# A change to a kernel

A Trainium2 kernel in raw Bass. Each change is traced through the code before it is run; then its result is given, and at the end why.

## The inputs

From the reference program:

~~~python
D_MODEL = 1024
BATCH = 1
SEQ = 1024
DEPTH = 1
N_HEADS = 8
HEAD_DIM = 64
ATT_WIDTH = N_HEADS * HEAD_DIM
PATTERNS = ((128, 1), (512, 4), (2048, 16))
SSM_GROUPS = 16
SSM_GROUP_CH = 16
SSM_WIDTH = SSM_GROUPS * SSM_GROUP_CH
SSM_STATE = 64
D_FF = 2048
CONV_W = 3
IN_WIDTH = 3 * ATT_WIDTH + SSM_WIDTH + 2 * D_MODEL
EPS = 1e-6
NEG_INF = -1e30
CHUNK = 128
A_GROUPS = 8
A_WIDTH = 512
A_HEAD = A_WIDTH // A_GROUPS
B_WIDTH = 512
CONV_WIDTH = 3
C_WIDTH = 512
POOL_WINDOWS = (2, 4, 8, 16)
C_GROUP = C_WIDTH // len(POOL_WINDOWS)
IN_TOTAL = 3 * A_WIDTH + 4 * B_WIDTH + 2 * C_WIDTH + 3 * D_MODEL
RMS_EPS = 1e-6
LN_EPS = 1e-5
_first_inputs = second_inputs
_narrow_inputs = second_inputs
_drawn_inputs = setup_inputs
def setup_inputs(seed=0):
    out = dict(first_inputs(seed))
    for name, value in second_inputs(seed + 1).items():
        if name != "x":
            out[name + "_2"] = value
    return out
def setup_inputs(seed=0):
    import zlib
    import numpy as np
    out = dict(_drawn_inputs(seed))
    spreads = {}
    factors = {'g_mix': 8.0,
     'b_gate': 8.0,
     'a_re': 64.0,
     'a_im': 46.8,
     'log_dt': 55.544,
     'b_re': 64.0,
     'b_im': 57.88,
     'c_re': 64.0,
     'c_im': 58.752,
     'b_glu': 8.0,
     'g_ffn': 5.034,
     'b_conv': 7.328}
    for name, (base, spread) in spreads.items():
        noise = np.random.default_rng([zlib.crc32(name.encode()), seed]).standard_normal(out[name].shape)
        drawn = base * np.exp(spread * noise) if base else spread * noise
        out[name] = __import__('jax').numpy.asarray(drawn.astype(out[name].dtype))
    for name, factor in factors.items():
        out[name] = (out[name] * factor).astype(out[name].dtype)
    return out
~~~

## The kernel

This version passes the check below. Parts that the changes do not touch are left out, as marked.

~~~python
from contextlib import ExitStack, contextmanager
import numpy as np
import concourse.bass as bass
from concourse import mybir
ACT = mybir.ActivationFunctionType
ALU = mybir.AluOpType
F32 = mybir.dt.float32
F32R = mybir.dt.float32r
P = 128
T = 1024
D = 1024
KD = D // P
HALF = 512
NB = 256
HEADS, HD = 8, 64
ATT = HEADS * HD
KA = ATT // P
SSM = 256
# ... lines 19 to 26 stand in the diff
K2 = W2 // P
QB = T // P
WINDOWS = (2, 4, 8, 16)
RMS_EPS, LN_EPS = 1e-6, 1e-5
TWO_PI_PARTS = (6.28125, 4058 / 2**21, 2 * np.pi - 6.28125 - 4058 / 2**21)
ROUND = 1.5 * 2**23
MASKED = -1e30
N_US, N_GATE, N_QKV, N_PROJ, N_OUT, N_FFN = 0, 1, 9, 15, 19, 23
# ... lines 35 to 40 stand in the diff
              conv_b_2=4)
ROWS_B = dict(w_conv=48, g_final=8, norm_g_2=8, conv_w_2=12, pool_scale_2=4)
def places(rows):
    at, out = 0, {}
    for name, n in rows.items():
        out[name] = at
# ... lines 47 to 54 stand in the diff
    def __call__(self, ins):
        ins.then_inc(self.sem, 1)
# ... lines 57 to 59 left out
    def loop(self, trips, per):
        start = self.base + self.n
        with self.eng.Fori(0, trips) as i:
            self.base, self.n = i * per + start, 0
            yield i
            assert self.n == per, (self.n, per)
        self.base, self.n = start + trips * per, 0
def constants():
    p, x = np.arange(P)[:, None], np.arange(T)[None, :]
    delta = p + (T - P) - x
    count = ((delta >= 0) & (delta <= 128)).astype(np.float64)
# ... lines 71 to 87 stand in the diff
    ctx = ExitStack()
    with ctx:
        base = -(-nc.sbuf_base // 32) * 32
        kib = 1024
        def at(name, shape, offset, dt=F32):
            return nc.alloc_sbuf_tensor_at(name, shape, dt, offset=base + offset)
# ... lines 94 to 101 left out
        CONST = 144 * kib
        spot = [CONST]
        def keep(name, shape, dt=F32):
            n = int(np.prod(shape[1:])) * 4
            t = at(name, shape, spot[0], dt)
            spot[0] += -(-n // 32) * 32
            return t
        ident = keep("ident", [P, P])
        ones = keep("ones", [P, P])
        cols_a = keep("cols_a", [P, P])
        cols_b = keep("cols_b", [P, P])
        mod = keep("mod", [P, 48])
        eps_rms = keep("eps_rms", [P, 1])
# ... lines 115 to 131 stand in the diff
        ln_g = keep("ln_g", [P, W2])
        ln_b = keep("ln_b", [P, W2])
        bs_row = keep("bs_row", [P, K2, P])
        w_pool = keep("w_pool", [P, 4, P])
        inv = keep("inv", [P, 4, 16])
        bn = keep("bn", [P, QB, 6])
        bn_mv = keep("bn_mv", [P, QB, 2])
        ln_rstd = keep("ln_rstd", [P, QB])
# ... lines 140 to 146 stand in the diff
        h_t = at("h_t", [P, KD, T], 160 * kib)
        ada_w = at("ada_w", [P, N_ADA_EARLY, KD, NB], 0)
# ... lines 149 to 155 left out
        nrm = at("nrm", [P, 2, T], 104 * kib)
# ... lines 157 to 169 stand in the diff
        k_ll = at("k_ll", [P, 2, T], 16 * kib, F32R)
# ... lines 171 to 173 left out
        bias = at("bias", [P, 2, T], 52 * kib)
# ... lines 175 to 181 left out
        ys_h = at("ys_h", [P, 2, T], 168 * kib, F32R)
        ys_l = at("ys_l", [P, 2, T], 176 * kib, F32R)
# ... lines 184 to 201 left out
        tiles = [(hh, qb) for hh in range(2) for long in range(QB - 1, QB // 2 - 1, -1) for qb in (long, QB - 1 - long)]
        NT = len(tiles)
        STAGED = 7
        ps = ctx.enter_context(nc.psum_tensor("ps", [P, 4, T], F32))
# ... lines 206 to 215 stand in the diff
            ah_ready a_ready xb_read bc_read bz_read bg_read bp_ready bh_ready b_ready xc_read pooled
            pool_done cz_read cp_ready ch_ready sa_ready pa_read sb_ready pb_read mb_ready sc_ready pc_read
            mc_ready m2_high m2_ready s5_in dt_ready lrdt_ready angle_ready turn_ready mod2_ready passed
# ... lines 219 to 223 left out
        gate_out, gate_back = pair("gate_out"), pair("gate_back")
        h_back, x2_back, row_out = pair("h_back"), pair("x2_back"), pair("row_out")
        ada0_in, x2_out = pair("ada0_in", N_ADA_EARLY // 2), pair("x2_out")
        at_a, n_a = places(ROWS_A)
        at_b, n_b = places(ROWS_B)
        assert n_a == P
        def col_a(name, j=0, n=1):
            return cols_a[:, at_a[name] + j:at_a[name] + j + n]
# ... lines 232 to 236 left out
        def slot(i):
            return ps[:, i, :]
# ... lines 239 to 261 left out
                sp.sem_inc(s["passed"], 1)
# ... lines 263 to 280 left out
                    sp.sem_inc(s["passed"], 1)
# ... lines 282 to 323 left out
                        sp.sem_inc(s["passed"], 1)
# ... lines 325 to 385 left out
            def split(n, k, landed, before=None, kc=KD, landed_ssm=None, place=None):
                src = raw[:, k] if place is None else place
                pool.wait_ge(w_in_[k], landed)
                if landed_ssm:
                    pool.wait_ge(ws_in[k], landed_ssm)
                if before is not None:
                    pool.wait_ge(s["gemm"], before)
                pool.sem_inc(s["passed"], 1)
                for half, done in enumerate((s["w_half"], s["w_split"])):
                    c = slice(half * kc // 2, (half + 1) * kc // 2)
                    nc.gpsimd.tensor_scalar(w_h[:, k, c, :], src[:, c, :], 1.0, None, ALU.mult).then_inc(s["w_high"], 1)
                    pool.wait_ge(s["w_high"], 2 * n + half + 1)
                    nc.gpsimd.tensor_tensor(w_l[:, k, c, :], src[:, c, :],
                                            w_h[:, k, c, :].bitcast(F32), ALU.subtract).then_inc(done, 1)
# ... lines 400 to 411 left out
            stage_step = Steps(pool, s["staged"])
# ... lines 413 to 451 left out
        def _(pe):
# ... lines 453 to 465 left out
            def product_pair(slots, k, kc, high, low, ready, base=0):
                for c in range(kc):
                    pe.wait_ge(ready, base + (c + 1))
                    for cg in range(2):
                        for th in range(2):
                            tok = slice(HALF * th, HALF * th + HALF)
                            for p, (w, x) in enumerate(((w_h, high), (w_h, low), (w_l, high))):
                                last = nc.tensor.matmul(slot(slots[cg])[:, tok], w[:, k, c, P * cg:P * cg + P], x[:, c, tok],
                                                        start=(c == 0 and p == 0), stop=(c == kc - 1 and p == 2),
                                                        skip_group_check=True)
                        if c == kc - 1:
                            last.then_inc(s["gemm"], 1)
            def rows_chunk(dst, k, t0, t, c):
                tok = slice((t0 + t) * P, (t0 + t + 1) * P)
                for p, (w, x) in enumerate(((w_h, act_h), (w_h, act_l), (w_l, act_h))):
                    last = nc.tensor.matmul(dst[:, NB * t:NB * t + NB], x[:, c, tok], w[:, k, c, :],
                                            start=(c == 0 and p == 0), stop=(c == KD - 1 and p == 2),
                                            skip_group_check=True)
                return last
            def product_rows(dst, k, t0):
                for t in range(4):
                    for c in range(KD):
                        last = rows_chunk(dst, k, t0, t, c)
# ... lines 489 to 536 stand in the diff
            nc.tensor.transpose(slot(0)[:, P:P + n_b], rows[0:n_b, 1, :], ident[0:n_b, 0:n_b]).then_inc(s["colt"], 1)
# ... lines 538 to 571 left out
            def ada_columns(i):
# ... lines 573 to 576 left out
                for b in (2 * i, 2 * i + 1):
                    dst = slot(2)[:, 2 * b:2 * b + 2]
# ... lines 579 to 591 left out
            for i in range(SUMMED, N_ADA_EARLY // 2):
# ... lines 593 to 613 stand in the diff
                    split_done(2 * i + N_QKV + b)
                    for cg in range(2):
                        if b:
                            pe.wait_ge(s["qkv_read"], AHEAD + 4 * i + cg + 1)
                        else:
                            pe.wait_ge(s["qkv_read"], AHEAD + 4 * i)
                        product(slot(cg), 1 - b, cg, KD, act_h, act_l).then_inc(s["gemm"], 1)
            for b in range(2):
                split_done(N_QKV + 4 + b)
                for h in range(2):
                    pe.wait_ge(s["qkv_read"], AHEAD + 8 + 2 * b + h - 1)
                    product_rows(slot(h), 1 - b, 4 * h).then_inc(s["gemm"], 1)
            pe.wait_ge(s["yg_ready"], 2)
            for o in range(2):
                for th in range(2):
                    tok = slice(HALF * th, HALF * th + HALF)
# ... lines 630 to 832 left out
            for p in range(2):
# ... lines 834 to 841 left out
                for cg in range(2):
                    c = 2 * p + cg
                    pe.wait_ge(s["pooled"], c + 1)
                    for th in range(2):
                        tok = slice(HALF * th, HALF * th + HALF)
# ... lines 847 to 858 left out
            pe.wait_ge(s["y_ready"], AHEAD + KD)
            for t in range(QB):
                if t >= 4:
                    pe.wait_ge(s["orow"], t - 3)
                for c in range(KD):
                    last = nc.tensor.transpose(slot(t % 4)[:, P * c:P * c + P], y_t[:, c, P * t:P * t + P], ident[:])
                last.then_inc(s["otr2"], 1)
        @block.scalar
# ... lines 867 to 878 stand in the diff
                                  a["log_dt"][0].rearrange("(t g) -> g t", g=2)[g].partition_broadcast(NSTATE))\
                       .then_inc(s["s5_in"], 16)
            act.dma_start(w_glu[:], a["w_glu"][0].rearrange("(k p) n -> p k n", p=P)).then_inc(s["s5_in"], 16)
            act.wait_ge(s["colt_read"], 1)
            A.activation(c_act[:], col_a("c", 0, KD), ACT.Silu).then_inc(s["c_ready"], 1)
# ... lines 884 to 890 stand in the diff
            def squares(k, ready, ahead=0):
                for c in range(KD):
                    if k == 0:
                        act.wait_ge(s["tr"], c + 1)
                        A.activation(h_t[:, c, :], slot(c % 4), ACT.Copy).then_inc(s["h_ready"], 1)
# ... lines 896 to 921 left out
            act.wait_ge(s["h_out"], 16)
# ... lines 923 to 961 stand in the diff
                    act.wait_ge(s["gemm"], 2 * i + units_before(N_QKV) + b + 1)
                    A.activation(qk[:, bass.ds(2 * i + b, 1), :].rearrange("p a n -> p (a n)"), slot(b), ACT.Copy)\
                     .then_inc(s["qkv_read"], 1)
            for b in range(2):
                for h in range(2):
                    act.wait_ge(s["gemm"], units_before(N_QKV + 4 + b) + h + 1)
                    A.activation(v_tok[:, 4 * h:4 * h + 4, NB * b:NB * b + NB],
                                 slot(h).rearrange("p (t n) -> p t n", t=4), ACT.Copy).then_inc(s["qkv_read"], 1)
            act.wait_ge(s["qkv_read"], AHEAD + 12)
# ... lines 971 to 1010 left out
            act.wait_ge(s["staged"], 4 * STAGED - 4)
            act.dma_start(proj_raw[:, 0:KA, :], weights("w_proj_att", slice(0, NB), k=KA)).then_inc(w_in_[1], 16)
            act.dma_start(proj_raw[:, KA:KA + 2, :], weights("w_proj_ssm", slice(0, NB), k=2)).then_inc(ws_in[1], 16)
            heads(HEADS // 2 - 1, True)
# ... lines 1015 to 1021 stand in the diff
                A.activation(in2_h[:, c, :], slot(c), ACT.Copy).then_inc(s["oh_ready"], 1)
            with act.Fori(0, 2) as i:
# ... lines 1024 to 1031 left out
            with act.Fori(0, 4) as q:
                for p in range(2):
                    for cg in range(2):
# ... lines 1035 to 1040 left out
                        A.activation(conv[:, cg, :], slot(cg), ACT.Identity,
                                     scale=cols_b[:, bass.ds(4 * q + (at_b["w_conv"] + c), 1)],
# ... lines 1043 to 1151 left out
        def _(dve):
# ... lines 1153 to 1158 left out
            ldt, dt, lrdt, ang, abr, abi, nr, den_, rcp, fr, fi, t0, t1 = (par[:, i, :] for i in range(13))
# ... lines 1160 to 1170 left out
                step(v.scalar_tensor_tensor(rest, turns, -part, rest, ALU.mult, ALU.add))
            step(v.tensor_scalar(rest, rest, 3.1415925, -3.1415925, ALU.min, ALU.max))
# ... lines 1173 to 1181 stand in the diff
            step(v.tensor_tensor(den_, den_, t0, ALU.add))
            step(v.reciprocal(rcp, den_))
            for dst, x, y, op in ((fr, nr, abi, ALU.add), (fi, abi, nr, ALU.subtract)):
# ... lines 1185 to 1224 left out
            def norm(nu, g, shift, rstd):
# ... lines 1226 to 1230 left out
                for c in range(KD):
                    dve.wait_ge(s["hi_ready"], KD * nu + c + 1)
                    high = act_h[:, c, :].bitcast(F32)
                    if shift is None:
                        ins = v.tensor_tensor(act_l[:, c, :], nrm[:, c % 2, :], high, ALU.subtract)
                    else:
                        ins = v.scalar_tensor_tensor(act_l[:, c, :], nrm[:, c % 2, :], shift(c), high, ALU.add, ALU.subtract)
# ... lines 1238 to 1249 left out
            dve.wait_ge(s["mod_ready"], 1)
# ... lines 1251 to 1328 stand in the diff
                                            log8[:, keys], ALU.mult, ALU.add))
            def smallest(p, t):
                e, qb = tiles[t % NT]
                n = (qb + 1) * P
                dve.wait_ge(s["s_ready"], NT * p + t + 1)
                if t >= 3:
                    if t % 2:
                        dve.wait_ge(s["pt0"], AHEAD + NT * p + t - 3)
                    else:
                        dve.wait_ge(s["pt1"], QB * p + (t - 4) // 2 + 1)
                dve.sem_inc(s["passed"], 1)
# ... lines 1340 to 1387 left out
            for o in range(2):
                dve.wait_ge(s["sig_ready"], 2)
                v.tensor_tensor(yg[:, o, :], yg[:, o, :], gate_st[:, o, :], ALU.mult).then_inc(s["y_gated"], 1)
# ... lines 1391 to 1397 left out
            v.scalar_tensor_tensor(gain[:, 1], mod[:, 4 * KD:5 * KD], 1.0, col_a("g_ffn", 0, KD), ALU.add, ALU.mult)\
# ... lines 1399 to 1405 stand in the diff
            dve.wait_ge(s["ys_ready"], 2)
            with step.loop(2, 4) as i:
                for b in range(2):
                    for cg in range(2):
                        c = 2 * b + cg
                        dve.wait_ge(gate_back[cg], 64 * i + 32 * (b + 1))
                        dve.wait_ge(s["gemm"], 8 * i + units_before(N_PROJ) + 4 * b + 2 * cg + 2)
                        step(v.tensor_tensor(mix[:, 0, :], slot(2 * cg), gate_in[:, cg, 0, :], ALU.mult))
                        v.tensor_tensor(mix[:, 1, :], slot(2 * cg + 1), gate_in[:, cg, 1, :], ALU.mult)\
                         .then_inc(s["proj_read"], 1)
# ... lines 1416 to 1616 left out
                v.tensor_tensor(br[:, cg, :], br[:, cg, :], slot(2 + cg), ALU.mult).then_inc(s["pc_read"], 1)
                dve.wait_ge(s["pc_read"], AHEAD + c + 1)
                v.tensor_tensor(merged[:, c, :], merged[:, c, :], br[:, cg, :], ALU.add).then_inc(s["mc_ready"], 1)
# ... lines 1620 to 1624 left out
                v.tensor_tensor(y_t[:, c, :], y_t[:, c, :], slot(c % 4), ALU.add).then_inc(s["y_ready"], 1)
# ... lines 1626 to 1645 left out
~~~

## The check

Each version is built for the chip and then run in the instruction-level simulator with its race detector on. The run must end, and the outputs must be finite and agree with the reference within bounds. A version can fail by a data race, a semaphore race, a deadlock, NaN or inf, wrong values, a read of memory that it has not written, or a refusal by the build. The simulator fills memory that was never written with NaN and refuses most reads of bytes that still belong to an earlier tile. The race detector takes semaphore waits and drains, with what follows from them, as order. Queue order serves between TensorE's matmuls and transposes, except in the row-tile case below; on another engine it does not order a compute instruction's write after an earlier compute instruction's read, whatever the distance. It also counts as data races, when nothing orders them, two engines on one PSUM bank and 32-partition quadrant, reads included; two matmuls from different row tiles of one tiling mode into one bank and quadrant; and two Pool instructions in which different Q7 cores both read or both write the same 16 partitions, the cores being counted from each operand's start partition. A wait on an engine's compute instruction covers its earlier compute instructions. Most reads of SBUF or PSUM bytes last written under another tensor's name are refused, padding included.

## Change 1, to the kernel above

~~~diff
--- before.py
+++ after.py
@@ -19,8 +19,9 @@
 GROUPS, GCH, NSTATE = 16, 16, 64
 STILES = GROUPS * NSTATE // P
 LOGT = 10
-LOGS = 6
-SHORT = 2**LOGS
+CHUNK = 8
+NCH = T // CHUNK
+LOGC = 3
 FF = 2048
 CONV = 3
 W2 = 512
@@ -35,6 +36,9 @@
 N_V2, N_A, N_GA, N_B, N_GB, N_C, N_GC, N_WO, N_END = 55, 57, 61, 69, 77, 85, 89, 97, 101
 N_ADA_EARLY, N_ADA = 8, 24
 SUMMED = 2
+S5_PE = dict(cct_done=1, drive_done=2, taps_done=4, bu_ready=5, local_done=7, y_done=8)
+S5_DVE = dict(zeros_ready=1, krylov_ready=2, ct_ready=4, read_out_ready=5, bu_read=6, x_ready=8, y_read=9)
+S5_ACT = dict(drive_ready=1, taps_ready=3, yc_ready=4)
 def units_before(n):
     return 2 * n if n <= N_PROJ else 30 + 4 * (n - N_PROJ) if n <= N_OUT else 2 * n + 8
 ROWS_A = dict(b_ada=48, g_mix=8, b_gate=16, g_ffn=8, b_conv=16, c=8, a_re=8, a_im=8, d_skip=2, b_glu=2,
@@ -47,8 +51,8 @@
         at += n
     return out, at
 AHEAD = 1
-RAISED = """gate_read bu_read qkv_read o_ready proj_read out_read down_read y_ready pv f_ready pa_read
-    pb_read pc_read mb_ready mc_ready bct_done y_done sa_ready sb_ready sc_ready pt0 sm_ready""".split()
+RAISED = """gate_read qkv_read o_ready proj_read out_read down_read y_ready pv f_ready pa_read
+    pb_read pc_read mb_ready mc_ready sa_ready sb_ready sc_ready pt0 sm_ready""".split()
 class Steps:
     def __init__(self, eng, sem):
         self.eng, self.sem, self.base, self.n = eng, sem, 0, 0
@@ -71,17 +75,11 @@
     count += (delta >= 0) & (delta <= 512) & (delta % 4 == 0)
     count += (delta >= 0) & (delta <= 2048) & (delta % 16 == 0)
     log8 = np.where(count > 0, 8 * np.log(np.maximum(count, 1)), MASKED)
-    ch, st = np.arange(P)[None, None, :], np.arange(P)[:, None, None]
-    k = np.arange(4)[None, :, None]
-    mask_b = (ch // GCH == 2 * k + st // NSTATE)
-    mask_c = mask_b.transpose(2, 1, 0)
     inv = np.stack([1.0 / np.minimum(np.arange(1, 17), w) for w in WINDOWS])
     return dict(
         k_ident=np.eye(P, dtype=np.float32),
         k_delta=np.ascontiguousarray(delta, np.float32),
         k_log8=np.ascontiguousarray(log8, np.float32),
-        k_mask_b=np.ascontiguousarray(mask_b, np.float32),
-        k_mask_c=np.ascontiguousarray(mask_c, np.float32),
         k_inv=np.ascontiguousarray(np.broadcast_to(inv[None], (P, 4, 16)), np.float32),
     )
 def build(nc, a, out):
@@ -115,17 +113,15 @@
         gain = keep("gain", [P, 2, KD])
         c_act = keep("c_act", [P, KD])
         late = spot[0]
-        mask_b = keep("mask_b", [P, 4, P])
-        mask_c = keep("mask_c", [P, 4, P])
         bb = keep("bb", [P, 2, STILES, GCH])
-        cc = keep("cc", [P, 2, 2, NSTATE])
-        mag = keep("mag", [P, STILES])
+        cc = keep("cc", [P, 2, 2, 2, NSTATE])
+        ct = keep("ct", [P, 3, STILES, GCH])
+        mag = keep("mag", [P, STILES, LOGC + 1])
         turn = keep("turn", [P, 2, STILES, LOGT])
-        cur = keep("cur", [P, 2, 4, LOGT])
-        cmag = keep("cmag", [P, 4])
-        bct_place = spot[0]
-        bct = keep("bct", [P, 2, 4, P])
+        step_turn = keep("step_turn", [P, 2, STILES, LOGC + 1])
+        power = keep("power", [P, 2, STILES, CHUNK + 1])
         w_glu = keep("w_glu", [P, 2, SSM])
+        prep = keep("prep", [P, 4, STILES, LOGT])
         assert spot[0] <= 160 * kib, spot[0] / kib
         spot[0] = late
         wst = keep("wst", [P, 8, P])
@@ -140,7 +136,6 @@
         assert spot[0] <= 160 * kib, spot[0] / kib
         x_tok = at("x_tok", [P, QB, D], 96 * kib)
         rows = at("rows", [P, 2, P], 200 * kib)
-        prep = at("prep", [P, 4, STILES, LOGT], bct_place)
         b_in = at("b_in", [P, 2, STILES, GCH], 201 * kib)
         prep2 = at("prep2", [P, STILES, GCH], 202 * kib + 512)
         par = at("par", [P, 13, STILES], 202 * kib)
@@ -157,13 +152,21 @@
         rstd2 = at("rstd2", [P, 2, T], 112 * kib)
         qk = at("qk", [P, 2 * KA, T], 96 * kib)
         s5 = at("s5", [P, 8, T], 96 * kib)
-        turns0 = at("turns0", [P, 2, STILES, SHORT], 203 * kib)
-        part0 = at("part0", [P, 2, 2, STILES, SHORT // 2], 96 * kib)
+        spin = at("spin", [P, 2, STILES, NCH], 96 * kib)
+        part0 = at("part0", [P, 2, 2, STILES, NCH // 2], 104 * kib)
+        u_c = at("u_c", [P, GROUPS, NCH], 120 * kib)
+        krylov = at("krylov", [P, 2, STILES, CHUNK, GCH], 168 * kib)
+        drive = at("drive", [P, STILES, 2, P], 176 * kib)
+        read_out = at("read_out", [P, 2, STILES, CHUNK, GCH], 168 * kib)
+        y_c = at("y_c", [P, GROUPS, NCH], 176 * kib)
+        toep = at("toep", [P, GROUPS, P], 160 * kib)
+        taps_s = at("taps_s", [P, GROUPS, GCH], 200 * kib)
+        zeros = at("zeros", [P, 2, (CHUNK - 1) * GCH], 201 * kib)
+        decay = at("decay", [P, STILES, NCH], 203 * kib)
         yg = at("yg", [P, 2, T], 160 * kib)
         v_tok = at("v_tok", [P, QB, ATT], 168 * kib)
         us = at("us", [P, 2, T], 184 * kib)
         gate_st = at("gate_st", [P, 2, T], 192 * kib)
-        bc = at("bc", [P, 4, P], 200 * kib)
         o_tok = at("o_tok", [P, QB, ATT], 184 * kib)
         q2 = at("q2", [P, 2, T], 0, F32R)
         k_hh = at("k_hh", [P, 2, T], 8 * kib, F32R)
@@ -206,10 +209,12 @@
         gates_d = nc.dram_tensor("gates_scratch", [2 * KD, P, T], F32).ap()
         h_d = nc.dram_tensor("h_scratch", [KD, P, T], F32).ap()
         x2_d = nc.dram_tensor("x2_scratch", [KD, P, T], F32).ap()
+        us_d = nc.dram_tensor("us_scratch", [2, P, T], F32).ap()
+        ys_d = nc.dram_tensor("ys_scratch", [2, P, T], F32).ap()
+        taps_d = nc.dram_tensor("taps_scratch", [GROUPS, GCH, 2 * CHUNK - 1, GCH], F32).ap()
         names = """vec_in const_in x_in late_in attn_in g_row_in dve act colt colt_read c_ready consts_ready tr
             h_ready h_out ada_done mod_ready mod_read sq_ready sq_used std_ready rstd_ready t_ready hi_ready
-            u_ready w_high w_half w_split gemm us_ready gate_read bc_ready bct_done bct_copied bu_ready bu_read
-            x_ready y_done y_read yg_ready qkv_read glu_done sig_ready ys_ready staged s_ready sm_ready
+            u_ready w_high w_half w_split gemm us_ready gate_read s5_pe s5_dve s5_act s5_store u_in s5_load yg_ready qkv_read glu_done sig_ready ys_ready staged s_ready sm_ready
             p_ready pt0 pt1 ptc0 ptc1 pv o_ready otr oh_ready ot_ready ysh proj_read mix_ready mh_ready
             merged_ready out_read acc_ready silu_ready a_read v_read fh_ready f_ready down_read x2_ready
             sums_ready ada_summed gate_half ada_row row_copied ptshort k0_ready ms2_ready diag_ready rstd2_ready wst_done wst_ready wst_masked v2_read vn_ready au_read sg_done sg_read az_read ap_ready
@@ -489,48 +494,65 @@
                 return last
             def split_done(n):
                 pe.wait_ge(s["w_split"], n + 1)
-            def gate_unit(ch, t, cg):
+            def gate_unit(j):
+                t, cg = j // 2, j % 2
                 if cg == 0:
-                    split_done(4 * ch + N_GATE + t)
-                j = 2 * t + cg
+                    split_done(N_GATE + t)
                 for th in range(2):
-                    if j:
-                        pe.wait_ge(s["gate_read"], AHEAD + 16 * ch + 2 * j + th - 1)
-                    else:
-                        pe.wait_ge(s["gate_read"], AHEAD + 16 * ch)
+                    pe.wait_ge(s["gate_read"], AHEAD + (2 * j + th - 1 if j else 0))
                     product_half(slot(0), (N_GATE + t) % 2, cg, KD, act_h, act_l, th)\
                         .then_inc(s["gemm"] if th else s["gate_half"], 1)
-            def s5_matrices(ch, t):
-                pe.wait_ge(s["bc_ready"], 4 * ch + t + 1)
-                if t:
-                    pe.wait_ge(s["bu_read"], AHEAD + 8 * ch + 2 * t - 1)
-                else:
-                    pe.wait_ge(s["bu_read"], AHEAD + 8 * ch)
-                for m in range(4):
-                    last = nc.tensor.transpose(slot(1)[:, P * m:P * m + P], bc[:, m, :], ident[:])
-                last.then_inc(s["bct_done"], 1)
-            def s5_in(ch, t):
-                pe.wait_ge(s["bct_copied"], 4 * ch + t + 1)
-                if t:
-                    pe.wait_ge(s["bu_read"], AHEAD + 8 * ch + 2 * t)
+            def group_rows(g):
+                return slice(NSTATE * (g % 2), NSTATE * (g % 2) + NSTATE)
+            def s5_columns():
                 for m in range(2):
-                    for th in range(2):
-                        tok = HALF * th
-                        last = nc.tensor.matmul(slot(1 + m)[:, tok:tok + HALF], bct[:, t % 2, m, :],
-                                                us[:, bass.ds(ch, 1), tok:tok + HALF].rearrange("p a n -> p (a n)"),
-                                                start=True, stop=True)
-                    last.then_inc(s["bu_ready"], 1)
-            def s5_out(ch, t):
-                pe.wait_ge(s["x_ready"], 4 * ch + t + 1)
-                if t == 0:
-                    pe.wait_ge(s["y_read"], ch)
-                for th in range(2):
-                    tok = slice(HALF * th, HALF * th + HALF)
+                    for h in range(2):
+                        last = nc.tensor.transpose(slot(3)[:, P * (2 * m + h):P * (2 * m + h) + P],
+                                                   cc[:, m, h].rearrange("p a n -> p (a n)"), ident[:])
+                last.then_inc(s["s5_pe"], 1)
+            def s5_matrices():
+                pe.wait_ge(s["s5_dve"], S5_DVE["krylov_ready"] + 1)
+                for j in range(STILES):
                     for m in range(2):
-                        last = nc.tensor.matmul(slot(3)[:, tok], bct[:, t % 2, 2 + m, :], s5[:, 6 + m, tok],
-                                                start=(t == 0 and m == 0), stop=(t == 3 and m == 1),
-                                                skip_group_check=True)
-                last.then_inc(s["y_done"], 1)
+                        last = nc.tensor.transpose(slot(1 + j // 4)[:, P * (2 * (j % 4) + m):P * (2 * (j % 4) + m) + P],
+                                                   krylov[:, m, j].rearrange("p t c -> p (t c)"), ident[:])
+                    if j % 4 == 3:
+                        last.then_inc(s["s5_pe"], 1)
+                pe.wait_ge(s["s5_dve"], S5_DVE["ct_ready"])
+                for g in range(GROUPS):
+                    for m in range(2):
+                        last = nc.tensor.matmul(slot(3)[:, GCH * g:GCH * g + GCH],
+                                                krylov[group_rows(g), m, g // 2].rearrange("p t c -> p (t c)"),
+                                                ct[group_rows(g), 2 * m, g // 2, :], start=(m == 0), stop=(m == 1))
+                last.then_inc(s["s5_pe"], 1)
+            def s5_in():
+                pe.wait_ge(s["s5_act"], S5_ACT["drive_ready"] + 1)
+                pe.wait_ge(s["u_in"], 16 * CHUNK)
+                for m in range(2):
+                    for g in range(GROUPS):
+                        j = g // 2
+                        last = nc.tensor.matmul(slot(1 + m)[group_rows(g), NCH * j:NCH * j + NCH],
+                                                drive[:, j, m, group_rows(g)], u_c[:, g, :], start=True, stop=True)
+                    last.then_inc(s["s5_pe"], 1)
+            def s5_local():
+                pe.wait_ge(s["s5_load"], 16 * CHUNK)
+                pe.wait_ge(s["s5_dve"], S5_DVE["bu_read"] + 1)
+                for g in range(GROUPS):
+                    last = nc.tensor.matmul(slot(1 + g // 8)[:, NCH * (g % 8):NCH * (g % 8) + NCH], toep[:, g, :], u_c[:, g, :],
+                                            start=(g % 4 == 0), stop=False, skip_group_check=True)
+                last.then_inc(s["s5_pe"], 1)
+            def s5_out():
+                pe.wait_ge(s["s5_dve"], S5_DVE["read_out_ready"])
+                pe.wait_ge(s["s5_dve"], S5_DVE["x_ready"])
+                for g in range(GROUPS):
+                    j = g // 2
+                    for m in range(2):
+                        last = nc.tensor.matmul(slot(1 + g // 8)[:, NCH * (g % 8):NCH * (g % 8) + NCH],
+                                                read_out[group_rows(g), m, j].rearrange("p t c -> p (t c)"),
+                                                s5[group_rows(g), 6 + m, NCH * j:NCH * j + NCH],
+                                                start=False, stop=(m == 1), skip_group_check=True)
+                    if g % 8 == 7:
+                        last.then_inc(s["s5_pe"], 1)
             pe.wait_ge(s["vec_in"], 16 * (len(ROWS_A) + len(ROWS_B)))
             pe.wait_ge(s["const_in"], 16)
             nc.tensor.transpose(slot(0)[:, 0:P], rows[:, 0, :], ident[:])
@@ -593,21 +615,15 @@
                 ada_columns(i)
             split_done(0)
             product_pair((0, 1), 0, KD, act_h, act_l, s["u_ready"])
+            pe.wait_ge(s["s5_in"], 16 * 9)
+            s5_columns()
             pe.wait_ge(s["us_ready"], 2)
             pe.wait_ge(s["mod_read"], 1)
-            with pe.Fori(0, 2) as ch:
-                s5_matrices(ch, 0)
-                s5_in(ch, 0)
-                for t in range(4):
-                    gate_unit(ch, t, 0)
-                    if t:
-                        s5_out(ch, t - 1)
-                    if t < 3:
-                        s5_matrices(ch, t + 1)
-                    gate_unit(ch, t, 1)
-                    if t < 3:
-                        s5_in(ch, t + 1)
-                s5_out(ch, 3)
+            between = {3: s5_matrices, 5: s5_in, 7: s5_local, 9: s5_out}
+            for j in range(2 * KD):
+                gate_unit(j)
+                if j in between:
+                    between[j]()
             pe.wait_ge(s["gate_read"], AHEAD + 4 * KD)
             with pe.Fori(0, 2) as i:
                 for b in range(2):
@@ -867,12 +883,12 @@
         def _(act):
             A = nc.scalar
             step = Steps(act, s["act"])
-            act.dma_start(mask_b[:], a["k_mask_b"]).then_inc(s["s5_in"], 16)
-            act.dma_start(mask_c[:], a["k_mask_c"]).then_inc(s["s5_in"], 16)
             for m, name in enumerate(("b_re", "b_im")):
                 act.dma_start(b_in[:, m], a[name][0].rearrange("(t g) n c -> (g n) t c", g=2)).then_inc(s["s5_in"], 16)
             for m, name in enumerate(("c_re", "c_im")):
-                act.dma_start(cc[:, m], a[name][0].rearrange("(h g) c n -> (g c) h n", h=2)).then_inc(s["s5_in"], 16)
+                for copy in range(2):
+                    act.dma_start(cc[:, m, :, copy, :], a[name][0].rearrange("(h g) c n -> (g c) h n", h=2))\
+                       .then_inc(s["s5_in"], 16)
             with nc.allow_non_contiguous_dma(reason="sixteen time steps, one value for each state"):
                 for g in range(2):
                     act.dma_start(par[NSTATE * g:NSTATE * g + NSTATE, 0, :],
@@ -884,7 +900,8 @@
             act.wait_ge(s["s5_in"], 16 * 9)
             A.activation(par[:, 1, :], par[:, 0, :], ACT.Exp).then_inc(s["dt_ready"], 1)
             act.wait_ge(s["lrdt_ready"], 1)
-            step(A.activation(mag[:], par[:, 2, :], ACT.Exp))
+            for i in range(LOGC + 1):
+                step(A.activation(mag[:, :, i], par[:, 2, :], ACT.Exp, scale=float(2**i)))
             act.wait_ge(s["angle_ready"], 1)
             step(A.activation(turn[:, 0], prep[:, 3, :, :], ACT.Sin))
             A.activation(turn[:, 1], prep[:, 2, :, :], ACT.Sin).then_inc(s["turn_ready"], 1)
@@ -923,39 +940,73 @@
             act.wait_ge(s["u_ready"], KD)
             for cg in range(2):
                 act.wait_ge(s["gemm"], cg + 1)
-                A.activation(us[:, cg, :], slot(cg), ACT.Copy).then_inc(s["us_ready"], 1)
-            def gate(ch, j):
+                A.activation(us[:, cg, :].rearrange("p (t k) -> p k t", t=CHUNK),
+                             slot(cg).rearrange("p (k t) -> p k t", t=CHUNK), ACT.Copy).then_inc(s["us_ready"], 1)
+            for cg in range(2):
+                act.wait_ge(s["us_ready"], cg + 1)
+                act.dma_start(us_d[cg], us[:, cg, :]).then_inc(s["s5_store"], 16)
+            def gate(j):
                 k = j % 2
                 if j >= 2:
-                    act.wait_ge(gate_out[k], AHEAD + 64 * ch + 16 * (j // 2))
-                else:
-                    act.wait_ge(gate_out[k], AHEAD + 64 * ch)
+                    act.wait_ge(gate_out[k], AHEAD + 16 * (j // 2))
                 for th in range(2):
                     tok = slice(HALF * th, HALF * th + HALF)
                     if th:
-                        act.wait_ge(s["gemm"], 8 * ch + units_before(N_GATE) + j + 1)
+                        act.wait_ge(s["gemm"], units_before(N_GATE) + j + 1)
                     else:
-                        act.wait_ge(s["gate_half"], 8 * ch + j + 1)
-                    act.sem_inc(s["passed"], 1)
+                        act.wait_ge(s["gate_half"], j + 1)
                     A.activation(gate_st[:, k, tok], slot(0)[:, tok], ACT.Sigmoid,
-                                 bias=cols_a[:, bass.ds(8 * ch + (at_a["b_gate"] + j), 1)]).then_inc(s["gate_read"], 1)
-                act.wait_ge(s["gate_read"], AHEAD + 16 * ch + 2 * j + 2)
-                act.dma_start(gates_d[bass.ds(8 * ch + j, 1)].rearrange("a p t -> p (a t)"), gate_st[:, k, :])\
-                   .then_inc(gate_out[k], 16)
-            def matrices(ch, t):
-                act.wait_ge(s["bct_done"], AHEAD + 4 * ch + t + 1)
-                A.activation(bct[:, t % 2].rearrange("p m n -> p (m n)"), slot(1)[:, 0:4 * P], ACT.Copy)\
-                 .then_inc(s["bct_copied"], 1)
-            with act.Fori(0, 2) as ch:
-                matrices(ch, 0)
-                for t in range(4):
-                    gate(ch, 2 * t)
-                    if t < 3:
-                        matrices(ch, t + 1)
-                    gate(ch, 2 * t + 1)
-                act.wait_ge(s["y_read"], ch + 1)
-                y = yg[:, bass.ds(ch, 1), :].rearrange("p a n -> p (a n)")
-                A.activation(y, y, ACT.Gelu_apprx_tanh).then_inc(s["yg_ready"], 1)
+                                 bias=col_a("b_gate", j)).then_inc(s["gate_read"], 1)
+                act.wait_ge(s["gate_read"], AHEAD + 2 * j + 2)
+                act.dma_start(gates_d[j], gate_st[:, k, :]).then_inc(gate_out[k], 16)
+            def chunks_back():
+                act.wait_ge(s["s5_store"], 32)
+                for i in range(CHUNK):
+                    act.dma_start(u_c[GCH * i:GCH * i + GCH, :, :],
+                                  us_d.rearrange("h (g c) (t k) -> t c (h g) k", c=GCH, t=CHUNK)[CHUNK - 1 - i])\
+                       .then_inc(s["u_in"], 16)
+            def matrices():
+                for i in range(2):
+                    act.wait_ge(s["s5_pe"], S5_PE["drive_done"] + i)
+                    A.activation(drive[:, 4 * i:4 * i + 4].rearrange("p j m n -> p (j m n)"), slot(1 + i), ACT.Copy)\
+                     .then_inc(s["s5_act"], 1)
+                act.wait_ge(s["s5_pe"], S5_PE["taps_done"])
+                A.activation(taps_s[:].rearrange("p g c -> p (g c)"), slot(3)[:, 0:GROUPS * GCH], ACT.Copy)\
+                 .then_inc(s["s5_act"], 1)
+                act.wait_ge(s["s5_dve"], S5_DVE["zeros_ready"])
+                act.dma_start(taps_d[:, :, 0:CHUNK - 1, :].rearrange("(a g) c q e -> (g c) a (q e)", a=2), zeros[:])\
+                   .then_inc(s["s5_store"], 16)
+                act.wait_ge(s["s5_act"], S5_ACT["taps_ready"])
+                for i in range(CHUNK):
+                    act.dma_start(taps_d.rearrange("g c q e -> q c g e")[CHUNK - 1 + i],
+                                  taps_s[GCH * i:GCH * i + GCH, :, :]).then_inc(s["s5_store"], 16)
+            def toeplitz():
+                act.wait_ge(s["s5_store"], 16 * (3 + CHUNK))
+                for i in range(CHUNK):
+                    act.dma_start(toep[GCH * i:GCH * i + GCH, :, :],
+                                  taps_d.rearrange("g c q e -> c g (q e)")[:, :, GCH * i:GCH * i + P])\
+                       .then_inc(s["s5_load"], 16)
+            def chunks_out():
+                for i in range(2):
+                    act.wait_ge(s["s5_pe"], S5_PE["y_done"] + i)
+                    A.activation(y_c[:, 8 * i:8 * i + 8, :].rearrange("p g k -> p (g k)"), slot(1 + i), ACT.Copy)\
+                     .then_inc(s["s5_act"], 1)
+                act.wait_ge(s["s5_act"], S5_ACT["yc_ready"] + 1)
+                for i in range(CHUNK):
+                    act.dma_start(ys_d.rearrange("h (g c) (t k) -> t c (h g) k", c=GCH, t=CHUNK)[i],
+                                  y_c[GCH * i:GCH * i + GCH, :, :]).then_inc(s["s5_store"], 16)
+            def outputs_back():
+                act.wait_ge(s["s5_store"], 16 * (3 + 2 * CHUNK))
+                for h in range(2):
+                    act.dma_start(yg[:, h, :], ys_d[h]).then_inc(s["s5_load"], 16)
+            behind = {1: chunks_back, 4: matrices, 5: toeplitz, 10: chunks_out, 12: outputs_back}
+            for j in range(2 * KD):
+                gate(j)
+                if j in behind:
+                    behind[j]()
+            for ch in range(2):
+                act.wait_ge(s["s5_dve"], S5_DVE["y_read"] + ch)
+                A.activation(yg[:, ch, :], yg[:, ch, :], ACT.Gelu_apprx_tanh).then_inc(s["yg_ready"], 1)
             act.wait_ge(s["yg_ready"], 2)
             with act.Fori(0, 4) as i:
                 for b in range(2):
@@ -1015,7 +1066,8 @@
             act.wait_ge(s["staged"], HEADS * STAGED - 4)
             for o in range(2):
                 act.wait_ge(s["y_gated"], o + 1)
-                A.activation(ys_h[:, o, :], yg[:, o, :], ACT.Copy).then_inc(s["ysh"], 1)
+                A.activation(ys_h[:, o, :].rearrange("p (k t) -> p k t", t=CHUNK),
+                             yg[:, o, :].rearrange("p (t k) -> p k t", t=CHUNK), ACT.Copy).then_inc(s["ysh"], 1)
             act.wait_ge(s["w_split"], N_PROJ + 1)
             for c in range(KA):
                 act.wait_ge(s["otr"], c + 1)
@@ -1173,9 +1225,9 @@
             step(v.scalar_tensor_tensor(comp, rest, -1.0, rest, ALU.mult, ALU.min))
             v.tensor_scalar(comp, comp, np.pi / 2, None, ALU.add).then_inc(s["angle_ready"], 1)
             dve.wait_ge(s["turn_ready"], 1)
-            cos1, sin1 = turn[:, 0, :, 0], turn[:, 1, :, 0]
-            step(v.tensor_tensor(abr, mag[:], cos1, ALU.mult))
-            step(v.tensor_tensor(abi, mag[:], sin1, ALU.mult))
+            for m, ab in enumerate((abr, abi)):
+                step(v.tensor_tensor(step_turn[:, m], turn[:, m, :, 0:LOGC + 1], mag[:], ALU.mult))
+                step(v.tensor_copy(ab, step_turn[:, m, :, 0]))
             step(v.tensor_scalar(nr, abr, 1.0, None, ALU.subtract))
             step(v.tensor_tensor(den_, a_re, a_re, ALU.mult))
             step(v.tensor_tensor(t0, a_im, a_im, ALU.mult))
@@ -1251,78 +1303,80 @@
             norm(0, gain[:, 0], lambda c: mod[:, c:c + 1], slot(3))
             dve.wait_ge(s["h_out"], 16)
             dve.wait_ge(s["u_ready"], KD)
-            step(v.memset(turns0[:, 0, :, 0:1], 1.0))
-            step(v.memset(turns0[:, 1, :, 0:1], 0.0))
-            for j in range(LOGS):
-                n = 2**j
+            v.memset(zeros[:], 0.0).then_inc(s["s5_dve"], 1)
+            def doubled(table, n, by):
                 for m in range(2):
-                    by = turn[:, m, :, j].unsqueeze(1).unsqueeze(3).to_broadcast([P, 2, STILES, n])
-                    step(v.tensor_tensor(part0[:, m, :, :, 0:n], turns0[:, :, :, 0:n], by, ALU.mult))
+                    f = by(m).unsqueeze(1).unsqueeze(3).to_broadcast([P, 2, STILES, n])
+                    step(v.tensor_tensor(part0[:, m, :, :, 0:n], table[:, :, :, 0:n], f, ALU.mult))
                 for m, op in enumerate((ALU.subtract, ALU.add)):
-                    step(v.tensor_tensor(turns0[:, m, :, n:2 * n], part0[:, 0, m, :, 0:n], part0[:, 1, 1 - m, :, 0:n], op))
+                    step(v.tensor_tensor(table[:, m, :, n:2 * n], part0[:, 0, m, :, 0:n], part0[:, 1, 1 - m, :, 0:n], op))
+            for table in (power, spin):
+                step(v.memset(table[:, 0, :, 0:1], 1.0))
+                step(v.memset(table[:, 1, :, 0:1], 0.0))
+            for i in range(LOGC):
+                doubled(power, 2**i, lambda m, i=i: step_turn[:, m, :, i])
+            step(v.tensor_copy(power[:, :, :, CHUNK], step_turn[:, :, :, LOGC]))
             cs, sn, wa, wb, wd, we, xre, xim = (s5[:, i, :] for i in range(8))
-            def matrices(ch, t):
-                if t:
-                    dve.wait_ge(s["bct_done"], AHEAD + 4 * ch + t)
+            def by_state(x):
+                return x.rearrange("p (j k) -> p j k", j=STILES)
+            def steps_of(m, k0):
+                return power[:, m, :, k0:k0 + CHUNK].unsqueeze(3).to_broadcast([P, STILES, CHUNK, GCH])
+            def over_steps(x):
+                return x.unsqueeze(2).to_broadcast([P, STILES, CHUNK, GCH])
+            tmp = wd.rearrange("p (j t c) -> p j t c", j=STILES, t=CHUNK)
+            for m, (x, y, op) in enumerate(((0, 1, ALU.subtract), (1, 0, ALU.add))):
+                step(v.tensor_tensor(krylov[:, m], steps_of(0, 0), over_steps(bb[:, x]), ALU.mult))
+                step(v.tensor_tensor(tmp, steps_of(1, 0), over_steps(bb[:, y]), ALU.mult))
+                v.tensor_tensor(krylov[:, m], krylov[:, m], tmp, op).then_inc(s["s5_dve"], 1)
+                dve.wait_ge(s["s5_dve"], S5_DVE["krylov_ready"] + m)
+            dve.wait_ge(s["s5_pe"], S5_PE["cct_done"])
+            for g in range(2):
+                own = slice(NSTATE * g, NSTATE * g + NSTATE)
+                step(v.tensor_copy(ct[own, 0:2].rearrange("p m j c -> p (m j) c"),
+                                   slot(3)[own, 0:4 * P].rearrange("p (j g c) -> p j g c", g=2, c=GCH)[:, :, g, :]))
+            v.tensor_scalar(ct[:, 2], ct[:, 1], -1.0, None, ALU.mult).then_inc(s["s5_dve"], 1)
+            for i in range(LOGC, LOGT):
+                doubled(spin, 2**(i - LOGC), lambda m, i=i: turn[:, m, :, i])
+            step(v.tensor_copy(decay[:], mag[:, :, LOGC:LOGC + 1].to_broadcast([P, STILES, NCH])))
+            step(v.memset(decay[:, :, 0:1], 0.0))
+            dve.wait_ge(s["s5_pe"], S5_PE["drive_done"] + 1)
+            dve.wait_ge(s["s5_pe"], S5_PE["taps_done"])
+            dve.wait_ge(s["s5_dve"], S5_DVE["ct_ready"])
+            step(v.tensor_tensor(read_out[:, 0], steps_of(0, 1), over_steps(ct[:, 0]), ALU.mult))
+            step(v.tensor_tensor(tmp, steps_of(1, 1), over_steps(ct[:, 1]), ALU.mult))
+            step(v.tensor_tensor(read_out[:, 0], read_out[:, 0], tmp, ALU.subtract))
+            step(v.tensor_tensor(read_out[:, 1], steps_of(1, 1), over_steps(ct[:, 0]), ALU.mult))
+            step(v.tensor_tensor(tmp, steps_of(0, 1), over_steps(ct[:, 1]), ALU.mult))
+            v.scalar_tensor_tensor(read_out[:, 1], read_out[:, 1], -1.0, tmp, ALU.mult, ALU.subtract)\
+             .then_inc(s["s5_dve"], 1)
+            dve.wait_ge(s["s5_pe"], S5_PE["bu_ready"])
+            step(v.tensor_tensor(wa, cs, slot(1), ALU.mult))
+            v.tensor_tensor(wb, sn, slot(1), ALU.mult).then_inc(s["s5_dve"], 1)
+            dve.wait_ge(s["s5_pe"], S5_PE["bu_ready"] + 1)
+            dve.wait_ge(s["s5_dve"], S5_DVE["read_out_ready"])
+            step(v.tensor_tensor(wd, sn, slot(2), ALU.mult))
+            v.tensor_tensor(we, cs, slot(2), ALU.mult).then_inc(s["s5_dve"], 1)
+            dve.wait_ge(s["s5_dve"], S5_DVE["bu_read"] + 1)
+            step(v.tensor_tensor(wa, wa, wd, ALU.add))
+            step(v.tensor_tensor(we, we, wb, ALU.subtract))
+            held = decay[:].rearrange("p j k -> p (j k)")
+            step(v.tensor_tensor_scan(wd, held, wa, 0.0, ALU.mult, ALU.add))
+            step(v.tensor_tensor_scan(wb, held, we, 0.0, ALU.mult, ALU.add))
+            dve.wait_ge(s["s5_pe"], S5_PE["local_done"])
+            for x in (xre, xim):
+                step(v.memset(by_state(x)[:, :, 0:1], 0.0))
+            for x, (p, q, op) in ((xre, (cs, sn, ALU.subtract)), (xim, (sn, cs, ALU.add))):
+                step(v.tensor_tensor(wa, p, wd, ALU.mult))
+                step(v.tensor_tensor(we, q, wb, ALU.mult))
+                ins = v.tensor_tensor(by_state(x)[:, :, 1:NCH], by_state(wa)[:, :, 0:NCH - 1], by_state(we)[:, :, 0:NCH - 1], op)
+                if x is xre:
+                    step(ins)
                 else:
-                    dve.wait_ge(s["bct_done"], AHEAD + 4 * ch)
-                for m in range(2):
-                    rep = bb[:, m, bass.ds(4 * ch + t, 1), :].to_broadcast([P, P // GCH, GCH])
-                    step(v.tensor_tensor(bc[:, m, :].rearrange("p (a c) -> p a c", c=GCH),
-                                         mask_b[:, t, :].rearrange("p (a c) -> p a c", c=GCH), rep, ALU.mult))
-                rep = cc[:, 0, bass.ds(ch, 1), :].to_broadcast([P, 2, NSTATE])
-                step(v.tensor_tensor(bc[:, 2, :].rearrange("p (a n) -> p a n", a=2),
-                                     mask_c[:, t, :].rearrange("p (a n) -> p a n", a=2), rep, ALU.mult))
-                rep = cc[:, 1, bass.ds(ch, 1), :].to_broadcast([P, 2, NSTATE])
-                v.scalar_tensor_tensor(bc[:, 3, :].rearrange("p (a n) -> p a n", a=2), rep, -1.0,
-                                       mask_c[:, t, :].rearrange("p (a n) -> p a n", a=2), ALU.mult, ALU.mult)\
-                 .then_inc(s["bc_ready"], 1)
-            with step.loop(2, 227 - 16 * LOGS) as ch:
-                for m in range(2):
-                    step(v.tensor_copy(cur[:, m], turn[:, m, bass.ds(4 * ch, 4), :]))
-                step(v.tensor_copy(cmag[:], mag[:, bass.ds(4 * ch, 4)]))
-                matrices(ch, 0)
-                for t in range(4):
-                    for m, table in enumerate((cs, sn)):
-                        step(v.tensor_copy(table[:, 0:SHORT],
-                                           turns0[:, m, bass.ds(4 * ch + t, 1), :].rearrange("p a n -> p (a n)")))
-                    for j in range(LOGS, LOGT):
-                        n = 2**j
-                        c1, s1 = cur[:, 0, t, j:j + 1], cur[:, 1, t, j:j + 1]
-                        step(v.tensor_scalar(wa[:, 0:n], sn[:, 0:n], s1, None, ALU.mult))
-                        step(v.tensor_scalar(wb[:, 0:n], cs[:, 0:n], s1, None, ALU.mult))
-                        step(v.scalar_tensor_tensor(cs[:, n:2 * n], cs[:, 0:n], c1, wa[:, 0:n], ALU.mult, ALU.subtract))
-                        step(v.scalar_tensor_tensor(sn[:, n:2 * n], sn[:, 0:n], c1, wb[:, 0:n], ALU.mult, ALU.add))
-                    if t < 3:
-                        matrices(ch, t + 1)
-                    dve.wait_ge(s["bu_ready"], 8 * ch + 2 * t + 1)
-                    step(v.tensor_tensor(wa, cs, slot(1), ALU.mult))
-                    v.tensor_tensor(wb, sn, slot(1), ALU.mult).then_inc(s["bu_read"], 1)
-                    dve.wait_ge(s["bu_ready"], 8 * ch + 2 * t + 2)
-                    step(v.tensor_tensor(wd, sn, slot(2), ALU.mult))
-                    v.tensor_tensor(we, cs, slot(2), ALU.mult).then_inc(s["bu_read"], 1)
-                    dve.wait_ge(s["bu_read"], AHEAD + 8 * ch + 2 * t + 2)
-                    step(v.tensor_tensor(wa, wa, wd, ALU.add))
-                    step(v.tensor_tensor(we, we, wb, ALU.subtract))
-                    decay = cmag[:, t:t + 1].to_broadcast([P, T])
-                    step(v.tensor_tensor_scan(wd, decay, wa, 0.0, ALU.mult, ALU.add))
-                    step(v.tensor_tensor_scan(wb, decay, we, 0.0, ALU.mult, ALU.add))
-                    step(v.tensor_tensor(wa, cs, wd, ALU.mult))
-                    step(v.tensor_tensor(we, sn, wb, ALU.mult))
-                    if t:
-                        dve.wait_ge(s["y_done"], AHEAD + 4 * ch + t)
-                    else:
-                        dve.wait_ge(s["y_done"], AHEAD + 4 * ch)
-                    step(v.tensor_tensor(xre, wa, we, ALU.subtract))
-                    step(v.tensor_tensor(wa, sn, wd, ALU.mult))
-                    step(v.tensor_tensor(we, cs, wb, ALU.mult))
-                    v.tensor_tensor(xim, wa, we, ALU.add).then_inc(s["x_ready"], 1)
-                    dve.wait_ge(s["x_ready"], 4 * ch + t + 1)
-                dve.wait_ge(s["y_done"], AHEAD + 4 * ch + 4)
-                one = us[:, bass.ds(ch, 1), :].rearrange("p a n -> p (a n)")
-                dst = yg[:, bass.ds(ch, 1), :].rearrange("p a n -> p (a n)")
-                v.scalar_tensor_tensor(dst, one, cols_a[:, bass.ds(ch + at_a["d_skip"], 1)], slot(3), ALU.mult, ALU.add)\
-                 .then_inc(s["y_read"], 1)
+                    ins.then_inc(s["s5_dve"], 1)
+            for ch in range(2):
+                dve.wait_ge(s["s5_load"], 16 * (CHUNK + 2))
+                v.scalar_tensor_tensor(yg[:, ch, :], us[:, ch, :], col_a("d_skip", ch), yg[:, ch, :], ALU.mult, ALU.add)\
+                 .then_inc(s["s5_dve"], 1)
             dve.wait_ge(s["qkv_read"], AHEAD + 12)
             def head_bias(p, e, keys=slice(0, T)):
                 step(v.scalar_tensor_tensor(bias[:, e % 2, keys], delta[:, keys], slopes[:, bass.ds(2 * p + e, 1)],
@@ -1399,7 +1453,10 @@
              .then_inc(s["mod_ready"], 1)
             for o in range(2):
                 dve.wait_ge(s["ysh"], o + 1)
-                v.tensor_tensor(ys_l[:, o, :], yg[:, o, :], ys_h[:, o, :].bitcast(F32), ALU.subtract).then_inc(s["ys_ready"], 1)
+                v.tensor_tensor(ys_l[:, o, :].rearrange("p (k t) -> p k t", t=CHUNK),
+                                yg[:, o, :].rearrange("p (t k) -> p k t", t=CHUNK),
+                                ys_h[:, o, :].bitcast(F32).rearrange("p (k t) -> p k t", t=CHUNK), ALU.subtract)\
+                 .then_inc(s["ys_ready"], 1)
             for c in range(KA):
                 dve.wait_ge(s["oh_ready"], c + 1)
                 v.tensor_tensor(in2_l[:, c, :], slot(c), in2_h[:, c, :].bitcast(F32), ALU.subtract).then_inc(s["ot_ready"], 1)
~~~

### Trace

1. Hunks in the diff's order.
 - Constants: `CHUNK = 8`, `NCH = 128`, `LOGC = 3` replace `LOGS`, `SHORT`. Dictionaries `S5_PE`, `S5_DVE`, `S5_ACT` name values of three counters. `RAISED` loses `bu_read`, `bct_done`, `y_done`.
 - Masks leave `constants()`. SBUF gains `ct`, `step_turn`, `power`, a wider `cc` and `mag`, and loses the masks, `cur`, `cmag`, `bct`. `prep` moves into the constants.
 - New overlays: `spin` 96k, `part0` 104k, `u_c` 120k, `krylov`/`read_out` 168k, `drive`/`y_c` 176k, `toep` 160k, `taps_s` 200k, `zeros` 201k, `decay` 203k. Three DRAM scratches are added.
 - PE: `s5_columns` (slot 3), `s5_matrices` (slots 1, 2, 3), `s5_in`, `s5_local`, `s5_out` (slots 1, 2), and gates unrolled to 16 units on slot 0.
 - ACT: loads of `cc` twice, four `mag` powers, `us` stored time-major, DMAs through DRAM, a permuted `ys_h`.
 - DVE: tables by doubling, `krylov`, `ct`, `read_out`, scans over chunks, a permuted `ys_l`.

2. Does the constant area still fit? New bytes after `late`: bb 1024, cc 2048, ct 1536, mag 128, turn 640, step_turn 256, power 576, w_glu 2048, prep 1280, in all 9536. Formerly: masks 4096, bb 1024, cc 1024, mag 32, turn 640, cur 320, cmag 32, bct 4096, w_glu 2048, in all 13312. The area shrinks. At the top, `decay` is 8·128·4 = 4096 bytes from 203k, the size that `turns0` had there.

3. Does `s5_in` still reach `16 * 9`? Two `b_in`, four `cc`, two `par`, one `w_glu` make nine DMAs. Removing two masks and adding two `cc` copies balances.

4. Counter order on DVE. `zeros` raises `s5_dve` to 1, the two `krylov` halves to 2 and 3, `ct[:, 2]` to 4, `read_out` to 5, the readers of slots 1 and 2 to 6 and 7, `xim` to 8, the two `yg` to 9 and 10. These match `S5_DVE`. On PE: columns 1, transposes 2 and 3, taps 4, two inputs 5 and 6, local 7, outputs 8 and 9. On ACT: drive 1 and 2, taps 3, `y_c` 4 and 5. All agree.

5. Is there a cycle among the waits? PE runs `s5_matrices` after unit 3, and ACT copies after gate 4. PE's unit 4 waits `gate_read` ≥ 1+8-1 = 8, which gates 0 to 3 supply. `s5_in` after unit 5 needs `drive_ready + 1` from ACT behind gate 4, and `u_in` 128 from behind gate 1. `s5_local` after unit 7 needs `s5_load` 128 from behind gate 5, where `s5_store` must reach 16·11: two `us`, one `zeros`, eight taps. `s5_out` after unit 9 needs DVE's 8, which needs `local_done` 7, already issued. No cycle.

6. Is slot 3 free for `s5_columns`? DVE's `norm(0, ..., slot(3))` reads it. `product_pair(..., s["u_ready"])` waits for 8, raised by the later DVE subtractions, which cover those reads. Slots 1 and 2 for the transposes: `us_ready` 2 and `mod_read` 1 are waited for. `krylov` at 168k overlays `h_t`, and DVE waits `h_out` first. Closed.

7. `ct`: the transpose of `cc[:, m, h]` puts states on partitions in two copies, and columns by group and channel. `[:, :, g, :]` picks groups of one parity, onto 64 partitions each. All of `ct[:, 0:2]` is written, then `ct[:, 2]`. PE waits for `ct_ready` before the taps, so nothing unwritten is read and DVE's read of slot 3 is finished.

8. The taps product. `nc.tensor.matmul(slot(3)[:, GCH * g:GCH * g + GCH], krylov[group_rows(g), m, g // 2]..., ct[group_rows(g), 2 * m, g // 2, :], ...)`. `group_rows(g)` is `slice(NSTATE * (g % 2), ...)`: partitions 0–63 for g=0 and 64–127 for g=1. The contraction is 64 rows. The Trainium skill's TensorE page says that the row of a matmul's tile position follows from where its operands start in SBUF. So g=0 runs on the row tile at 0, and g=1 on the row tile at 64.
 Where does each write? The stationary operand has 128 columns, so outputs cover partitions 0–127. For g=0 the columns are 0–15, for g=1 16–31, for g=8 128–143, for g=15 240–255. All 256 columns are 1 KiB, in the first bank of slot 3. Hence both row tiles write the same bank and all four quadrants.

9. Does anything order g=0 against g=1? The loop over 16 groups and two m has no wait inside; only the last matmul increments `s5_pe`. The check says that queue order does not serve between different row tiles of one tiling mode in one bank and quadrant. The Trainium skill's PSUM page says different row tiles may not access one bank at the same time and that software must synchronise them; at four or more columns per matmul it measured a collision error. Here N is 16. The disjoint columns do not help, since the unit is bank and quadrant. The tiling mode is the same for each, 64 rows by 128 columns. This is a data race on every run, first between g=0, m=1 and g=1, m=0.

10. `s5_in`: contraction 128, outputs at 64-partition column tiles, one row tile. No such race. `s5_local` also contracts over 128. `s5_out` again uses `read_out[group_rows(g), ...]` with 64 rows into `slot(1 + g // 8)`; four adjacent groups share a bank, so the race repeats there.

11. Who writes `cs` and `sn`? They are `s5[:, 0]` and `s5[:, 1]`, at 96k–104k. The only writers printed are `doubled(spin, ...)` and the memsets, under the name `spin`. DVE's `v.tensor_tensor(wa, cs, slot(1), ALU.mult)` thus reads bytes last written under another tensor's name, which the check refuses. When? It waits `S5_PE["bu_ready"]` = 5, which PE raises after taps (4). So this second fault is met later than the race.

12. Other overlays. `part0` at 104k–112k is written and read under its own name; `tmp` is `wd` of `s5`, written before each read. `u_c` at 120k is overwritten by `xre`/`xim` memsets only after `local_done`. `read_out` waits for `taps_done` before replacing `krylov`. `yg` over `toep` is loaded after `y_c` is stored, hence after `s5_out`. The last `toep` window is 112+128 = 240 = 15·16 columns, inside the row.

13. Forecast: two faults. The row-tile race in the taps of `s5_matrices` is certain on every schedule and comes first; the refused read of `spin` bytes as `cs` follows. No earlier fault appears in the printed lines. A data race is the likely first failure, with the refused read as the alternative should the row-tile race not be reported first.

Verdict before the run: it fails with a data race (chance of passing: 5 in 100).

### Result

The version failed with a data race.

~~~text
PsumBankConflict: PSUM bank conflict (core 0): PE WRITE(ps) and the earlier PE WRITE(ps) both use PSUM bank 6, partitions 0-31, and nothing orders them: the earlier instruction is PE instruction #418 and engine PE is only synchronized with PE instructions through #352. PSUM collision: two Tensor Engine matmuls from different row tiles (stationary operands at SBUF partitions 0 and 64, tiling mode 64x128) write the same PSUM bank quadrant (partitions 0-127 and 0-127) without ordering. The PE array runs different row tiles of one tiling mode concurrently; on trn2 this is NRT error 1004 (PSUM_COLLISION) at 4 or more fp32 columns per matmul and silently wrong sums at 1-2 columns.
Prior Instruction I-1957 :  PE Matmult out=[dt.float32@ps_set+3072:[[4096, 128], [1, 16]]] in=[dt.float32@ct_66_set+256:[[384, 64], [1, 16]], dt.float32@krylov_104_set+1024:[[2048, 64], [1, 128]]] start_tensor_calc=False stop_tensor_calc=True tile_size=(64, 128) tile_position=(0, 0) 
Current Instruction I-1958 :  PE Matmult out=[dt.float32@ps_set+3088:[[4096, 128], [1, 16]]] in=[dt.float32@ct_66_set+24576:[[384, 64], [1, 16]], dt.float32@krylov_104_set+131072:[[2048, 64], [1, 128]]] start_tensor_calc=True stop_tensor_calc=False tile_size=(64, 128) tile_position=(64, 0) 
~~~

## Trying a fix

Steps 8 and 9 found this fault. Instructions I-1957 (g=0, m=1, `tile_position=(0, 0)`) and I-1958 (g=1, m=0, `(64, 0)`) are the taps matmuls, both in bank 6 at columns 0–15 and 16–31. Each parity needs its own bank; steps 10 and 11 name two more faults to mend.

~~~diff
--- before.py
+++ after.py
@@ -522,5 +522,6 @@
                 for g in range(GROUPS):
                     for m in range(2):
-                        last = nc.tensor.matmul(slot(3)[:, GCH * g:GCH * g + GCH],
+                        at_g = HALF * (g % 2) + GCH * (g // 2)
+                        last = nc.tensor.matmul(slot(3)[:, at_g:at_g + GCH],
                                                 krylov[group_rows(g), m, g // 2].rearrange("p t c -> p (t c)"),
                                                 ct[group_rows(g), 2 * m, g // 2, :], start=(m == 0), stop=(m == 1))
@@ -539,18 +540,18 @@
                 pe.wait_ge(s["s5_dve"], S5_DVE["bu_read"] + 1)
                 for g in range(GROUPS):
-                    last = nc.tensor.matmul(slot(1 + g // 8)[:, NCH * (g % 8):NCH * (g % 8) + NCH], toep[:, g, :], u_c[:, g, :],
-                                            start=(g % 4 == 0), stop=False, skip_group_check=True)
+                    last = nc.tensor.matmul(slot(1 + g % 2)[:, NCH * (g // 2):NCH * (g // 2) + NCH], toep[:, g, :], u_c[:, g, :],
+                                            start=(g % 8 < 2), stop=False, skip_group_check=True)
                 last.then_inc(s["s5_pe"], 1)
             def s5_out():
                 pe.wait_ge(s["s5_dve"], S5_DVE["read_out_ready"])
                 pe.wait_ge(s["s5_dve"], S5_DVE["x_ready"])
-                for g in range(GROUPS):
+                for g in (*range(0, GROUPS, 2), *range(1, GROUPS, 2)):
                     j = g // 2
                     for m in range(2):
-                        last = nc.tensor.matmul(slot(1 + g // 8)[:, NCH * (g % 8):NCH * (g % 8) + NCH],
+                        last = nc.tensor.matmul(slot(1 + g % 2)[:, NCH * j:NCH * j + NCH],
                                                 read_out[group_rows(g), m, j].rearrange("p t c -> p (t c)"),
                                                 s5[group_rows(g), 6 + m, NCH * j:NCH * j + NCH],
                                                 start=False, stop=(m == 1), skip_group_check=True)
-                    if g % 8 == 7:
+                    if j == STILES - 1:
                         last.then_inc(s["s5_pe"], 1)
             pe.wait_ge(s["vec_in"], 16 * (len(ROWS_A) + len(ROWS_B)))
@@ -972,5 +973,6 @@
                      .then_inc(s["s5_act"], 1)
                 act.wait_ge(s["s5_pe"], S5_PE["taps_done"])
-                A.activation(taps_s[:].rearrange("p g c -> p (g c)"), slot(3)[:, 0:GROUPS * GCH], ACT.Copy)\
+                A.activation(taps_s[:].rearrange("p (j r) c -> p r j c", r=2),
+                             slot(3).rearrange("p (r j c) -> p r j c", r=2, c=GCH)[:, :, 0:STILES, :], ACT.Copy)\
                  .then_inc(s["s5_act"], 1)
                 act.wait_ge(s["s5_dve"], S5_DVE["zeros_ready"])
@@ -990,5 +992,6 @@
                 for i in range(2):
                     act.wait_ge(s["s5_pe"], S5_PE["y_done"] + i)
-                    A.activation(y_c[:, 8 * i:8 * i + 8, :].rearrange("p g k -> p (g k)"), slot(1 + i), ACT.Copy)\
+                    A.activation(y_c[:].rearrange("p (j r) k -> p r j k", r=2)[:, i, :, :],
+                                 slot(1 + i).rearrange("p (j k) -> p j k", k=NCH), ACT.Copy)\
                      .then_inc(s["s5_act"], 1)
                 act.wait_ge(s["s5_act"], S5_ACT["yc_ready"] + 1)
@@ -1317,5 +1320,6 @@
                 doubled(power, 2**i, lambda m, i=i: step_turn[:, m, :, i])
             step(v.tensor_copy(power[:, :, :, CHUNK], step_turn[:, :, :, LOGC]))
-            cs, sn, wa, wb, wd, we, xre, xim = (s5[:, i, :] for i in range(8))
+            cs, sn = (spin[:, m].rearrange("p j k -> p (j k)") for m in range(2))
+            wa, wb, wd, we, xre, xim = (s5[:, i, :] for i in range(2, 8))
             def by_state(x):
                 return x.rearrange("p (j k) -> p j k", j=STILES)
~~~

Even and odd taps now use banks 6 and 7. In `s5_out` even groups write slot 1 and odd ones slot 2, so no bank meets both row tiles; the four starts of `s5_local` are still the first in their banks. Both ACT copies restore group order, and `cs`, `sn` are read as `spin`. Counts and space are unchanged. The risk is a fault in left-out lines, an overlay or wrong values that the race hid. Chance of passing: 72 in 100.

The patched version passed the check.

The pass confirms that the patched kernel meets no race, refused read or wrong value in the check. It does not show that `s5_out` or the reads of `cs` and `sn` would have failed on their own, since all three places were mended in one try, and it settles nothing about a chip. The patch cures the fault: no wait is added, and the chunked algorithm is kept whole.

## Why change 1 failed

The rule: two TensorE matmuls from different row tiles of one tiling mode may not write one PSUM bank and quadrant without order. It stands in the check, the message and the Trainium skill's PSUM page. A chip would be harmed: that page measured error 1004 for such pairs at four or more fp32 columns. Before the change, the S5 products contracted over 128 rows with masked matrices.

The trace in hindsight. Step 9 decided it, on the tiles and banks set out in step 8, and named the very pair. Step 6 leans on lines left out inside `norm` for where slot 3 is read. The run settles the order asked about in step 13: the race is met before any refused read. The faults of steps 10 and 11 were not reached by the failing run; the patched version mends both, so neither was run by itself.

To carry over. When a change splits a full-height contraction into matmuls on 64-partition slices, list for each the operand start partition and the output bank and quadrants: slices at 0 and 64 in one tiling mode whose outputs share a quadrant need different banks, or a wait or an explicit drain between, even if their columns are disjoint.
